# A change to a kernel

A Trainium2 kernel in Tile for eight cores. Each change is traced through the code before it is run; then its result is given, and at the end why.

## The inputs

From the reference program:

~~~python
D_MODEL = 1024
BATCH = 1
SEQ = 1024
DEPTH = 1
DEC_BATCH = 1
DEC_SEQ = 1024
PAST_LEN = 128
HEAD_DIM = 64
HEADS_PER_GROUP = 4
ATTN_PATTERNS = ((128, 1), (512, 4), (2048, 16))
N_ATTN_HEADS = HEADS_PER_GROUP * len(ATTN_PATTERNS)
ATTN_WIDTH = N_ATTN_HEADS * HEAD_DIM
ATTN_OUT_WIDTH = HEADS_PER_GROUP * HEAD_DIM
ROPE_DIM = HEAD_DIM // 4
ROPE_THETA = 500000.0
POOL_WINDOWS = (2, 4, 8, 16)
POOL_WIDTH = D_MODEL // 2
POOL_GROUP = POOL_WIDTH // len(POOL_WINDOWS)
IN_WIDTH = POOL_WIDTH + 3 * ATTN_WIDTH
D_FF = -(-8 * D_MODEL // (3 * 256)) * 256
BLOCK_Q = 64
NORM_EPS = 1e-6
kernel_name = "gated_pool_dilated_attn_encoder"
_drawn_inputs = setup_float32
def setup_float32(seed: int = 0) -> dict:
    key = jax.random.key(0)
    ks = jax.random.split(key, 18)
    f32 = jnp.float32
    def dense(k, shape, fan_in):
        return jax.random.normal(k, shape, f32) * (fan_in ** -0.5)
    def gain(k, shape):
        return 1.0 + 0.05 * jax.random.normal(k, shape, f32)
    return {
        "x_prompt": jax.random.normal(ks[0], (BATCH, SEQ, D_MODEL), f32),
        "x_sample": jax.random.normal(ks[1], (DEC_BATCH, DEC_SEQ, D_MODEL), f32),
        "norm_mix": gain(ks[2], (DEPTH, D_MODEL)),
        "w_in": dense(ks[3], (DEPTH, D_MODEL, IN_WIDTH), D_MODEL),
        "pool_maps": dense(ks[4], (DEPTH, len(POOL_WINDOWS), POOL_GROUP, POOL_GROUP), POOL_GROUP),
        "pool_scale": gain(ks[5], (DEPTH, POOL_WIDTH)),
        "w_up_pool": dense(ks[6], (DEPTH, POOL_WIDTH, D_MODEL), POOL_WIDTH),
        "w_up_attn": dense(ks[7], (DEPTH, ATTN_OUT_WIDTH, D_MODEL), ATTN_OUT_WIDTH),
        "w_gate": dense(ks[8], (DEPTH, D_MODEL, 2 * D_MODEL), D_MODEL),
        "b_gate": 0.02 * jax.random.normal(ks[9], (DEPTH, 2 * D_MODEL), f32),
        "w_out": dense(ks[10], (DEPTH, D_MODEL, D_MODEL), D_MODEL),
        "norm_ffn": gain(ks[11], (DEPTH, D_MODEL)),
        "w_ffn_gate": dense(ks[12], (DEPTH, D_MODEL, D_FF), D_MODEL),
        "w_ffn_up": dense(ks[13], (DEPTH, D_MODEL, D_FF), D_MODEL),
        "w_ffn_down": dense(ks[14], (DEPTH, D_FF, D_MODEL), D_FF),
        "norm_final": gain(ks[15], (D_MODEL,)),
    }
def setup_float32(seed=0):
    import zlib
    import numpy as np
    out = dict(_drawn_inputs(seed))
    spreads = {}
    factors = {'b_gate': 8.0}
    for name, (base, spread) in spreads.items():
        noise = np.random.default_rng([zlib.crc32(name.encode()), seed]).standard_normal(out[name].shape)
        drawn = base * np.exp(spread * noise) if base else spread * noise
        out[name] = __import__('jax').numpy.asarray(drawn.astype(out[name].dtype))
    for name, factor in factors.items():
        out[name] = (out[name] * factor).astype(out[name].dtype)
    return out
def setup_inputs():
    return {k: jnp.asarray(v).astype(jnp.bfloat16) for k, v in setup_float32(0).items()}
~~~

## The kernel

This version passes the check below.

~~~python
import numpy as np
import ml_dtypes
import concourse.bass as bass
from concourse import mybir
from concourse.kernels.custom_comms.mesh import tile_mesh_alltoall_device
from concourse.libnrt import PhysicalAddress, get_dma_mask_from_physical, logical_to_physical_core_id
BF = mybir.dt.bfloat16
F32 = mybir.dt.float32
ACT = mybir.ActivationFunctionType
ALU = mybir.AluOpType
GROUPS = [list(range(8))]
EPS = 1e-6
NEG = -1e30
def input_shard_spec():
    return {}
def _tables():
    half = 8
    inv = (500000.0 ** (-np.arange(half, dtype=np.float32) / half)).astype(np.float32)
    ang = np.arange(1024, dtype=np.float32)[:, None] * inv[None, :]
    cos, sin = np.cos(ang).T, np.sin(ang).T
    c = np.ones((128, 1024), np.float32)
    s = np.zeros((128, 1024), np.float32)
    rot = np.zeros((128, 128), np.float32)
    for b in (0, 64):
        c[b : b + 8] = cos
        c[b + 8 : b + 16] = cos
        s[b : b + 8] = sin
        s[b + 8 : b + 16] = sin
        for e in range(8):
            rot[b + e + 8, b + e] = -1.0
            rot[b + e, b + e + 8] = 1.0
    q = np.arange(128)[:, None]
    k = np.arange(256)[None, :]
    mid = np.where((k >= q) & (k <= q + 128), 0.0, NEG)
    first = np.where(np.abs(k - q) <= 64, 0.0, NEG)
    last = np.where(np.abs(k - 128 - q) <= 64, 0.0, NEG)
    k2 = np.arange(128)[None, :]
    m2 = np.where((q % 2) == (k2 % 2), 0.0, NEG)
    ident = np.eye(128)
    pos = np.arange(1024)
    icnt = np.zeros((4, 1024), np.float32)
    for i, w in enumerate((2, 4, 8, 16)):
        lo = np.clip(pos - w // 2, 0, 1024)
        hi = np.clip(pos + w // 2, 0, 1024)
        icnt[i] = 1.0 / (hi - lo).astype(np.float32)
    bf = ml_dtypes.bfloat16
    return (
        ident.astype(bf),
        np.concatenate([rot, mid, first, last, m2], axis=1).astype(bf),
        np.concatenate([c, s], axis=1).astype(bf),
        icnt,
    )
def kernel(tc, ins, outs):
    nc = tc.nc
    pid = nc.partition_id()
    E = mybir.EngineType
    with tc.manual_schedule(engines={E.PE, E.SP, E.Activation, E.DVE, E.Pool}):
        _body(tc, nc, pid, ins, outs)
def _body(tc, nc, pid, ins, outs):
    hh = pid & 3
    seq = pid >> 2
    idn_np, pack_np, cs_np, icnt_np = _tables()
    idn_d = nc.inline_tensor(idn_np)
    pack_d = nc.inline_tensor(pack_np)
    cs_d = nc.inline_tensor(cs_np)
    icnt_d = nc.inline_tensor(icnt_np)
    w_in = ins["w_in"][0]
    xs_d = (ins["x_prompt"][0], ins["x_sample"][0])
    with (
        tc.sbuf_pool(name="const", bufs=1) as cp,
        tc.sbuf_pool(name="act", bufs=1) as ap,
        tc.sbuf_pool(name="work", bufs=2) as wp,
        tc.sbuf_pool(name="wring", bufs=1) as rp,
        tc.tile_pool(name="dram", bufs=1, space=bass.MemoryType.DRAM) as dp,
        tc.psum_pool(name="ps", bufs=1) as pp,
    ):
        def bank(tag, dt=F32, shape=(128, 512)):
            return pp.tile(list(shape), dt, name="ps" + tag, tag=tag, bufs=2)
        def wtile(nm):
            return rp.tile([128, 4096], BF, name=nm, tag="wring", bufs=7)
        e_ctx = tc.sbuf_pool(name="early", bufs=1)
        ep = e_ctx.__enter__()
        warm = cp.tile([128, 1], F32, name="warm")
        nc.vector.memset(warm[:], 0.0)
        x_seq = [ep.tile([128, 2, 1024], BF, name=f"x_seq{i}", tag=f"X{i}") for i in range(4)]
        def load_x(i0):
            def pair(x):
                for i in (i0, i0 + 1):
                    nc.sync.dma_start(
                        x_seq[i][:], x[256 * i : 256 * i + 256, :].rearrange("(t p) f -> p t f", p=128)
                    )
            with tc.If(seq < 1) as arm:
                pair(xs_d[0])
            with arm.Else():
                pair(xs_d[1])
        load_x(0)
        wqkv = ep.tile([128, 8, 9, 64], BF, name="wqkv", tag="W")
        wq_src = w_in[:, 512:2816].rearrange(
            "(kt p) (t g hd e) -> p kt t g (hd e)", p=128, t=3, g=3, hd=4
        )
        col = hh * 64
        def wq_load(eng, sl, t, g):
            eng.dma_start(wqkv[:, :, sl, :], wq_src[:, :, t, g, bass.ds(col, 64)])
        idn = cp.tile([128, 128], BF, name="idn")
        nc.scalar.dma_start(idn[:], idn_d[:, :])
        ident = idn[:, 0:128]
        vrow = [cp.tile([n, 128], BF, name=f"vrow{n}") for n in (8, 24)]
        nc.scalar.dma_start(vrow[0][:], ins["norm_mix"][0].rearrange("(m p) -> m p", p=128))
        nc.scalar.activation(warm[:], warm[:], ACT.Exp)
        for g in range(3):
            wq_load(nc.sync, 6 + g, 2, g)
        nc.gpsimd.dma_start(vrow[1][0:8, :], ins["norm_ffn"][0].rearrange("(m p) -> m p", p=128))
        nc.gpsimd.dma_start(vrow[1][8:24, :], ins["b_gate"][0].rearrange("(m p) -> m p", p=128))
        load_x(2)
        wq_load(nc.sync, 2, 0, 2)
        wq_load(nc.sync, 3, 1, 2)
        pack = cp.tile([128, 1024], BF, name="pack")
        nc.sync.dma_start(pack[:], pack_d[:, :])
        rotm = pack[:, 0:128]
        m_mid, m_first, m_last = (pack[:, 128 + 256 * i : 384 + 256 * i] for i in range(3))
        m2 = pack[:, 896:1024]
        cs = ep.tile([128, 2048], BF, name="cs")
        nc.sync.dma_start(cs[:], cs_d[:, :])
        wq_load(nc.sync, 0, 0, 0)
        wq_load(nc.sync, 1, 0, 1)
        wq_load(nc.sync, 4, 1, 0)
        wq_load(nc.sync, 5, 1, 1)
        xo = ap.tile([128, 2, 1024], BF, name="xo")
        for a in range(2):
            nc.sync.dma_start(xo[:, a, :], xs_d[a][bass.ds(pid * 128, 128), :])
        wpool = ep.tile([128, 8, 128], BF, name="wpool")
        nc.sync.dma_start(
            wpool[:],
            w_in.rearrange("(kt p) c -> p kt c", p=128)[:, :, bass.ds(hh * 128, 128)],
        )
        icnt = ep.tile([128, 1024], F32, name="icnt")
        nc.sync.dma_start(icnt[:], icnt_d[bass.ds(hh, 1), :].partition_broadcast(128))
        pmap = ep.tile([128, 128], BF, name="pmap")
        nc.sync.dma_start(
            pmap[:],
            ins["pool_maps"][0].rearrange("g c d -> (g c) d")[bass.ds(hh * 128, 128), :],
        )
        pscale = cp.tile([128, 1], BF, name="pscale")
        nc.sync.dma_start(
            pscale[:], ins["pool_scale"].rearrange("o (c u) -> (o c) u", u=1)[bass.ds(hh * 128, 128), :]
        )
        wg_src = ins["w_gate"][0].rearrange("(kt p) c -> p kt c", p=128)
        wg, wo = [], []
        def load_wg(i):
            t = wtile("wg")
            nc.sync.dma_start(
                t[:].rearrange("p (kt c) -> p kt c", kt=8), wg_src[:, :, 512 * i : 512 * i + 512]
            )
            wg.append(t)
        wo_src = ins["w_out"][0].rearrange("(kt p) c -> p kt c", p=128)
        def load_wo(i):
            t = wtile("wo")
            nc.sync.dma_start(
                t[:].rearrange("p (kt c) -> p kt c", kt=8), wo_src[:, :, 512 * i : 512 * i + 512]
            )
            wo.append(t)
        wua = ap.tile([128, 2, 1024], BF, name="wua")
        gfin = cp.tile([128, 1024], BF, name="gfin")
        load_wg(0)
        load_wg(1)
        neghalf = cp.tile([128, 1], F32, name="neghalf")
        nc.gpsimd.memset(neghalf[:], -0.5)
        def rstd(ss_ap):
            v = wp.tile([128, 1], F32, name="rv", tag="rv", bufs=4)
            r = wp.tile([128, 1], F32, name="rr", tag="rr", bufs=4)
            nc.gpsimd.tensor_scalar(v[:], ss_ap, 1.0 / 1024, EPS, op0=ALU.mult, op1=ALU.add)
            nc.gpsimd.tensor_tensor(r[:], v[:], neghalf[:], op=ALU.pow)
            return r
        def sumsq(x_ap, dst):
            junk = wp.tile([128, 1024], BF, name="junk", tag="junk", bufs=2)
            nc.scalar.activation(junk[:, 0 : x_ap.shape[1]], x_ap, ACT.Square, accum_out=dst)
        def diag_of(r):
            d = wp.tile([128, 128], BF, name="diag", tag="diag", bufs=5)
            nc.vector.tensor_scalar(d[:], ident, r[:], None, op0=ALU.mult)
            return d
        def scaled_T(x_ap, d, gT, dst):
            for q in range(2):
                ps = bank("A", F32, (128, 4, 128))
                for kt in range(4):
                    c0 = 128 * (4 * q + kt)
                    nc.tensor.matmul(ps[:, kt, :], lhsT=x_ap[:, c0 : c0 + 128], rhs=d[:], start=True, stop=True)
                nc.vector.tensor_tensor(
                    dst[:, 4 * q : 4 * q + 4, :], ps[:],
                    gT[:, 4 * q : 4 * q + 4].unsqueeze(2).to_broadcast([128, 4, 128]), op=ALU.mult,
                )
        hT = ep.tile([128, 8, 1024], BF, name="hT")
        hO = ap.tile([128, 8, 256], BF, name="hO")
        vtok = ep.tile([128, 8, 3, 64], BF, name="vtok")
        vd = dp.tile([1024, 3, 64], BF, name="vd")
        ss_all = cp.tile([128, 12], F32, name="ss_all")
        gv = cp.tile([128, 32], F32, name="gv")
        gmT, gfT = gv[:, 0:8], gv[:, 8:16]
        bgh = gv[:, 16:32]
        q01 = ep.tile([128, 1024], BF, name="q01")
        k01 = ep.tile([128, 1024], BF, name="k01")
        q2 = ep.tile([64, 1024], BF, name="q2")
        k2 = ep.tile([64, 1024], BF, name="k2")
        def norm_start(i):
            src = x_seq[i // 2][:, i % 2, :] if i < 8 else xo[:, i - 8, :]
            sumsq(src, ss_all[:, i : i + 1])
            return src, diag_of(rstd(ss_all[:, i : i + 1]))
        def vproj(i):
            pv = bank("B")
            for kt in range(8):
                nc.tensor.matmul(
                    pv[:, 0:192], lhsT=hT[:, kt, i * 128 : i * 128 + 128], rhs=wqkv[:, kt, 6:9, :],
                    start=kt == 0, stop=kt == 7,
                )
            nc.scalar.copy(vtok[:, i], pv[:, 0:192].rearrange("p (g e) -> p g e", g=3))
        rope_pending = []
        def qk_mm(hf, c):
            s0 = (0, 4, 2)[c]
            sl = slice(512 * hf, 512 * hf + 512)
            ps = bank("M")
            for kt in range(8):
                nc.tensor.matmul(
                    ps[:], lhsT=wqkv[:, kt, s0 : s0 + 2, :].rearrange("p a e -> p (a e)"), rhs=hT[:, kt, sl],
                    start=kt == 0, stop=kt == 7,
                )
            qb = ep.tile([128, 512], BF, name="qb", tag="qb", bufs=2)
            nc.scalar.copy(qb[:], ps[:])
            rope_pending.append((hf, c, qb))
        def rope():
            hf, c, qb = rope_pending.pop(0)
            sl = slice(512 * hf, 512 * hf + 512)
            pr = bank("C")
            nc.tensor.matmul(pr[:], lhsT=rotm, rhs=qb[:], start=True, stop=True)
            t1 = ep.tile([128, 512], BF, name="t1", tag="t1", bufs=2)
            t2 = ep.tile([128, 512], BF, name="t2", tag="t2", bufs=2)
            nc.vector.tensor_tensor(t1[:], qb[:], cs[:, sl], op=ALU.mult)
            nc.vector.tensor_tensor(t2[:], pr[:], cs[:, 1024 + 512 * hf : 1536 + 512 * hf], op=ALU.mult)
            if c == 2:
                nc.vector.tensor_tensor(q2[:, sl], t1[0:64], t2[0:64], op=ALU.add)
                nc.vector.tensor_tensor(k2[:, sl], t1[64:128], t2[64:128], op=ALU.add)
            else:
                nc.vector.tensor_tensor((q01, k01)[c][:, sl], t1[:], t2[:], op=ALU.add)
        vflat = vd[:].rearrange("n g e -> n (g e)")
        def vstore(hf):
            nc.sync.dma_start(
                vflat[512 * hf : 512 * hf + 512, :].rearrange("(t p) c -> p t c", p=128),
                vtok[:, 4 * hf : 4 * hf + 4].rearrange("p t g e -> p t (g e)"),
            )
        ones = ep.tile([128, 512], BF, name="ones")
        nc.gpsimd.memset(ones[:], 1.0)
        st = [norm_start(i) for i in range(4)]
        gps = bank("B", BF, (128, 1024))
        nc.tensor.transpose(gps[:, 0:8], vrow[0][:], ident[0:8, 0:8])
        nc.vector.tensor_copy(gmT, gps[:, 0:8])
        after = {
            5: [lambda: qk_mm(0, 2)],
            6: [rope, lambda: qk_mm(0, 0)],
            7: [rope, lambda: qk_mm(0, 1)],
        }
        for i in range(8):
            src, d = st.pop(0)
            scaled_T(src, d, gmT, hT[:, :, i * 128 : i * 128 + 128])
            if i + 4 < 10:
                st.append(norm_start(i + 4))
            if i > 0:
                vproj(i - 1)
            if i == 4:
                vstore(0)
                load_wg(2)
            for fn in after.get(i, ()):
                fn()
        gps = bank("A", BF, (128, 1024))
        nc.tensor.transpose(gps[:, 0:24], vrow[1][:], ident[0:24, 0:24])
        nc.vector.tensor_copy(gfT, gps[:, 0:8])
        nc.vector.tensor_scalar(bgh, gps[:, 8:24], 0.5, None, op0=ALU.mult)
        vproj(7)
        vstore(1)
        v0 = ep.tile([128, 7, 64], BF, name="v0")
        nc.gpsimd.tensor_copy(v0[0:64], vtok[64:128, 0:7, 0, :])
        nc.gpsimd.tensor_copy(v0[64:128], vtok[0:64, 1:8, 0, :])
        v2 = ep.tile([128, 8, 64], BF, name="v2")
        nc.sync.dma_start(v2[:], vd[:, 2, :].rearrange("(i c) e -> i c e", c=8))
        v1 = ep.tile([128, 4, 2, 64], BF, name="v1")
        for b in range(2):
            nc.sync.dma_start(
                v1[:, :, b, :], vd[512 * b : 512 * b + 512, 1, :].rearrange("(p r) e -> p r e", r=4)
            )
        load_wg(3)
        wup = wtile("wup")
        nc.sync.dma_start(
            wup[:].rearrange("p (kt c) -> p kt c", kt=4),
            ins["w_up_pool"][0].rearrange("(kt p) c -> p kt c", p=128),
        )
        nc.sync.dma_start(wua[:], ins["w_up_attn"][0].rearrange("(kt p) c -> p kt c", p=128))
        load_wo(0)
        load_wo(1)
        nc.sync.dma_start(gfin[:], ins["norm_final"][:].unsqueeze(0).partition_broadcast(128))
        qk_mm(1, 2)
        rope()
        src, d = st.pop(0)
        scaled_T(src, d, gmT, hO[:, :, 0:128])
        qk_mm(1, 0)
        rope()
        src, d = st.pop(0)
        scaled_T(src, d, gmT, hO[:, :, 128:256])
        qk_mm(1, 1)
        u = ep.tile([128, 1024], F32, name="u", tag="X1")
        cum = ep.tile([128, 1048], F32, name="cum", tag="X0")
        nc.vector.memset(cum[:, 0:9], 0.0)
        pscale_f = cp.tile([128, 1], F32, name="pscale_f")
        nc.vector.tensor_copy(pscale_f[:], pscale[:])
        def pool_mm(hf):
            ps = bank("M")
            for kt in range(8):
                nc.tensor.matmul(
                    ps[:], lhsT=wpool[:, kt, :], rhs=hT[:, kt, 512 * hf : 512 * hf + 512],
                    start=kt == 0, stop=kt == 7,
                )
            nc.scalar.copy(u[:, 512 * hf : 512 * hf + 512], ps[:])
        def pool_scan(hf):
            nc.vector.tensor_tensor_scan(
                cum[:, 9 + 512 * hf : 521 + 512 * hf], ones[:], u[:, 512 * hf : 512 * hf + 512],
                initial=0.0 if hf == 0 else cum[:, 520:521], op0=ALU.mult, op1=ALU.add,
            )
        pool_mm(0)
        rope()
        rope()
        pool_mm(1)
        w2 = nc.s_assert_within(
            ((hh & 1) + 1) * (((hh >> 1) * 3) + 1), 1, 8,
            skip_runtime_bounds_check_because="a power of two picked by two bits of the core index",
        )
        w2c = nc.s_assert_within(8 - w2, 0, 7, skip_runtime_bounds_check_because="w2 is 1 to 8")
        df = ep.tile([128, 1024], F32, name="df", tag="X2")
        pooled = ep.tile([128, 1024], BF, name="pooled")
        def pool_tail():
            nc.vector.tensor_copy(cum[:, 1033:1041], cum[:, 1032:1033].to_broadcast([128, 8]))
        def pool_diff(hf):
            sl = slice(512 * hf, 512 * hf + 512)
            nc.vector.tensor_tensor(
                df[:, sl], cum[:, bass.ds(w2 + (8 + 512 * hf), 512)], cum[:, bass.ds(w2c + 512 * hf, 512)],
                op=ALU.subtract,
            )
        def pool_mean(hf):
            sl = slice(512 * hf, 512 * hf + 512)
            nc.vector.tensor_tensor(df[:, sl], df[:, sl], icnt[:, sl], op=ALU.mult)
        def pool_sub(hf):
            sl = slice(512 * hf, 512 * hf + 512)
            nc.vector.tensor_tensor(pooled[:, sl], df[:, sl], u[:, sl], op=ALU.subtract)
        mixp = ep.tile([128, 8, 128], BF, name="mixp")
        def pool_map(hf):
            ps = bank("M")
            nc.tensor.matmul(ps[:], lhsT=pmap[:], rhs=pooled[:, 512 * hf : 512 * hf + 512], start=True, stop=True)
            nc.scalar.activation(
                mixp[:, 4 * hf : 4 * hf + 4, :].rearrange("p t c -> p (t c)"), ps[:], ACT.Copy, scale=pscale_f[:]
            )
        th = ap.tile([128, 16, 256], BF, name="th")
        ga = ap.tile([128, 8, 256], BF, name="ga")
        pmx = ap.tile([128, 8, 128], BF, name="pmx")
        def gate(m):
            wv = wg[m // 4][:].rearrange("p (kt c) -> p kt c", kt=8)
            ps = bank("M")
            for kt in range(8):
                nc.tensor.matmul(
                    ps[:, 0:256], lhsT=wv[:, kt, 128 * (m % 4) : 128 * (m % 4) + 128], rhs=hO[:, kt, :],
                    start=kt == 0, stop=kt == 7,
                )
            nc.scalar.activation(th[:, m, :], ps[:, 0:256], ACT.Tanh, bias=bgh[:, m : m + 1], scale=0.5)
        def a_up(m):
            wupv = wup[:].rearrange("p (kt c) -> p kt c", kt=4)
            pmv = pmx[:].rearrange("p (a g) t -> p g a t", a=2)
            ps = bank("MC"[m % 2])
            for kt in range(4):
                nc.tensor.matmul(
                    ps[:, 0:256], lhsT=wupv[:, kt, 128 * m : 128 * m + 128], rhs=pmv[:, kt],
                    start=kt == 0, stop=kt == 3,
                )
            nc.vector.scalar_tensor_tensor(
                ga[:, m, :], th[:, m, :], 1.0, ps[:, 0:256], op0=ALU.add, op1=ALU.mult
            )
        og = [ep.tile([128, 8, 66], F32, name=f"og{g}") for g in range(3)]
        jobs = []
        q2v = q2[:].rearrange("e (i c) -> e c i", c=8)
        k2v = k2[:].rearrange("e (i c) -> e c i", c=8)
        for c in range(8):
            jobs.append((2, c, q2v[:, c], k2v[:, c], m2, [v2[:, c, :]]))
        q1v = q01[64:128, :].rearrange("e (j r) -> e r j", r=4)
        k1v = k01[64:128, :].rearrange("e (j r) -> e r j", r=4)
        for r in range(4):
            for b in range(2):
                jobs.append(
                    (1, r * 2 + b, q1v[:, r, 128 * b : 128 * b + 128], k1v[:, r, :], (m_first, m_last)[b],
                     [v1[:, r, 0, :], v1[:, r, 1, :]])
                )
        for i in range(8):
            q_ap = q01[0:64, 128 * i : 128 * i + 128]
            if i == 0:
                jobs.append((0, i, q_ap, k01[0:64, 0:256], m_first, [vtok[:, 0, 0, :], vtok[:, 1, 0, :]]))
            elif i == 7:
                jobs.append((0, i, q_ap, k01[0:64, 768:1024], m_last, [vtok[:, 6, 0, :], vtok[:, 7, 0, :]]))
            else:
                jobs.append(
                    (0, i, q_ap, k01[0:64, 128 * i - 64 : 128 * i + 192], m_mid, [v0[:, i - 1, :], v0[:, i, :]])
                )
        pes, pTs = {}, {}
        po_now = [None]
        def at_S(j):
            g, t, q_ap, k_ap, mask, _ = jobs[j]
            n = mask.shape[1]
            ps = bank("B")
            nc.tensor.matmul(ps[:, 0:n], lhsT=q_ap, rhs=k_ap, start=True, stop=True)
            sm = ep.tile([128, 256], F32, name="sm", tag="sm", bufs=3)
            nm = og[g][:, t, 65:66]
            nc.vector.tensor_tensor_reduce(
                sm[:, 0:n], ps[:, 0:n], mask, scale=-0.125, scalar=1e38, op0=ALU.add, op1=ALU.min, accum_out=nm
            )
            pe = ep.tile([128, 256], BF, name="pe", tag="pe", bufs=3)
            nc.scalar.activation(
                pe[:, 0:n], sm[:, 0:n], ACT.Exp, bias=nm, scale=-1.0, accum_out=og[g][:, t, 64:65]
            )
            pes[j] = pe
        def at_T(j):
            n = len(jobs[j][5])
            pe = pes.pop(j)
            tp = bank("A", BF, (128, 8, 128))
            for i in range(n):
                nc.tensor.transpose(tp[:, i, :], pe[:, 128 * i : 128 * i + 128], ident)
            pT = ep.tile([128, 2, 128], BF, name="pT", tag="pT", bufs=3)
            nc.vector.tensor_copy(pT[:, 0:n, :], tp[:, 0:n, :])
            pTs[j] = pT
        def at_AV(j):
            g, t, _, _, _, vs = jobs[j]
            pT = pTs.pop(j)
            if j % 4 == 0:
                po_now[0] = bank("C", F32, (128, 4, 64))
            po = po_now[0]
            for i, v in enumerate(vs):
                nc.tensor.matmul(po[:, j % 4, :], lhsT=pT[:, i, :], rhs=v, start=i == 0, stop=i == len(vs) - 1)
            if j % 4 == 3:
                nc.scalar.copy(og[g][:, t - 3 : t + 1, 0:64], po[:])
        scr = [None, dp.tile([1024, 66], F32, name="scr1"), dp.tile([1024, 66], F32, name="scr2")]
        tg = [og[0], ep.tile([128, 8, 66], F32, name="t1g"), ep.tile([128, 8, 66], F32, name="t2g")]
        def to_tokens(g):
            if g == 2:
                nc.sync.dma_start(scr[2][:].rearrange("(i c) e -> i c e", c=8), og[2][:])
            else:
                s1v = scr[1][:].rearrange("(b p r) e -> p r b e", b=2, r=4)
                o1v = og[1][:].rearrange("p (r b) e -> p r b e", b=2)
                for b in range(2):
                    nc.sync.dma_start(s1v[:, :, b, :], o1v[:, :, b, :])
            nc.sync.dma_start(tg[g][:], scr[g][:].rearrange("(t p) e -> p t e", p=128))
        m12 = ep.tile([128, 8, 66], F32, name="m12")
        def combine(xs, out_nm, out_den, out_o, n, last):
            V = nc.vector
            w = wp.tile([128, 2, 8], F32, name="cw", tag="cw", bufs=3)
            dd = wp.tile([128, 2, 8], F32, name="cd", tag="cd", bufs=3)
            big = ep.tile([128, 2, 8, 64], F32, name="big", tag="big", bufs=2)
            def weights():
                V.tensor_tensor(out_nm, xs[0][2], xs[1][2], op=ALU.min)
                for i in range(2):
                    V.tensor_tensor(w[:, i, 0:n], out_nm, xs[i][2], op=ALU.subtract)
                nc.scalar.activation(w[:, :, 0:n], w[:, :, 0:n], ACT.Exp)
            def den():
                for i in range(2):
                    V.tensor_tensor(dd[:, i, 0:n], w[:, i, 0:n], xs[i][1], op=ALU.mult)
                V.tensor_tensor(out_den, dd[:, 0, 0:n], dd[:, 1, 0:n], op=ALU.add)
                if last:
                    V.reciprocal(out_den, out_den)
                    for i in range(2):
                        V.tensor_tensor(w[:, i, 0:n], w[:, i, 0:n], out_den, op=ALU.mult)
            def scale(i):
                V.tensor_tensor(
                    big[:, i, 0:n], xs[i][0], w[:, i, 0:n].unsqueeze(2).to_broadcast([128, n, 64]), op=ALU.mult
                )
            def add():
                V.tensor_tensor(out_o, big[:, 0, 0:n], big[:, 1, 0:n], op=ALU.add)
            return [weights, den, lambda: scale(0), lambda: scale(1), add]
        def parts_of(t, lo, hi):
            return (t[:, lo:hi, 0:64], t[:, lo:hi, 64], t[:, lo:hi, 65])
        mrg = ep.tile([128, 8, 64], BF, name="mrg")
        fin = ep.tile([128, 2, 8], F32, name="fin")
        def pre_merge():
            return combine(
                [parts_of(tg[1], 0, 8), parts_of(tg[2], 0, 8)],
                m12[:, :, 65], m12[:, :, 64], m12[:, :, 0:64], 8, False,
            )
        def merge(hf):
            lo, hi = 4 * hf, 4 * hf + 4
            return combine(
                [parts_of(tg[0], lo, hi), parts_of(m12, lo, hi)],
                fin[:, 0, lo:hi], fin[:, 1, lo:hi], mrg[:, lo:hi, :], 4, True,
            )
        fg_src = ins["w_ffn_gate"][0].rearrange("(kt p) c -> p kt c", p=128)
        fu_src = ins["w_ffn_up"][0].rearrange("(kt p) c -> p kt c", p=128)
        fgu = []
        def load_fgu(j):
            t = wtile("fgu")
            tv = t[:].rearrange("p (u kt c) -> p u kt c", u=2, kt=8)
            first = nc.sync.dma_start(tv[:, 0], fg_src[:, :, 256 * j : 256 * j + 256])
            nc.sync.dma_start(tv[:, 1], fu_src[:, :, 256 * j : 256 * j + 256])
            fgu.append(tv)
            return first
        def a2a_pool():
            tile_mesh_alltoall_device(tc, pmx[:], mixp[:], replica_groups=GROUPS)
        NJ = len(jobs)
        side = {
            1: [lambda: pool_scan(0)],
            2: [lambda: pool_scan(1)],
            3: [pool_tail, lambda: pool_diff(0)],
            4: [lambda: pool_mean(0)],
            5: [lambda: pool_sub(0)],
            6: [lambda: pool_diff(1)],
            7: [lambda: pool_mean(1)],
            8: [lambda: pool_sub(1)],
            9: [lambda: pool_map(0), lambda: pool_map(1), a2a_pool],
            10: [lambda: to_tokens(2), lambda: load_fgu(0)],
            18: [lambda: to_tokens(1), lambda: load_fgu(1)],
        }
        pm = pre_merge()
        for k in range(5):
            side[22 + k] = [pm[k]]
        gates = list(range(16))
        for j in range(NJ + 3):
            if j < NJ:
                at_S(j)
            if 0 <= j - 2 < NJ:
                at_T(j - 2)
            if 0 <= j - 3 < NJ:
                at_AV(j - 3)
            if j != 9 and j % 2 == 0 and len(gates) > 2 or j % 6 == 1:
                gate(gates.pop(0))
            for fn in side.get(j, ()):
                fn()
            if j == NJ + 2:
                m0, m1 = merge(0), merge(1)
                for fn in m0:
                    fn()
        while gates:
            gate(gates.pop(0))
        for fn in m1:
            fn()
        mrv = ap.tile([128, 8, 64], BF, name="mrv")
        tile_mesh_alltoall_device(tc, mrv[:], mrg[:], replica_groups=GROUPS)
        e_ctx.__exit__(None, None, None)
        l_ctx = tc.sbuf_pool(name="late", bufs=1, reuse_waits="tile")
        lp = l_ctx.__enter__()
        fd_src = ins["w_ffn_down"][0].rearrange("(ft p) c -> p ft c", p=128)
        fd = []
        for m in range(8):
            a_up(m)
        mT = ap.tile([128, 2, 256], BF, name="mT")
        tp = bank("A", BF, (128, 8, 128))
        for a in range(2):
            for kt in range(2):
                nc.tensor.transpose(
                    tp[:, kt * 2 + a, :],
                    mrv[:, 4 * a + 2 * kt : 4 * a + 2 * kt + 2, :].rearrange("p s e -> p (s e)"),
                    ident,
                )
        mT_copy = nc.vector.tensor_copy(mT[:].rearrange("p k t -> p (k t)"), tp[:, 0:4, :].rearrange("p a t -> p (a t)"))
        for j in range(2, 11):
            first = load_fgu(j)
            if j == 2:
                tc.add_manual_dep(
                    first.ins, mT_copy.ins.name,
                    mybir.DependencyInfo(mybir.DependencyClass.Sync, mybir.DependencyReason.DATA),
                    reason="the exchange goes first on the DMA engines",
                )
        for j in range(6):
            n = 4 if j < 5 else 2
            t = lp.tile([128, n, 1024], BF, name=f"fd{j}")
            nc.sync.dma_start(t[:], fd_src[:, 4 * j : 4 * j + n, :])
            fd.append(t)
        mixT = lp.tile([128, 8, 256], BF, name="mixT")
        for m in range(8):
            ps = bank("MC"[m % 2])
            for kt in range(2):
                nc.tensor.matmul(
                    ps[:, 0:256], lhsT=wua[:, kt, 128 * m : 128 * m + 128], rhs=mT[:, kt, :],
                    start=kt == 0, stop=kt == 1,
                )
            gb = wp.tile([128, 256], BF, name="gb", tag="gb", bufs=3)
            nc.vector.scalar_tensor_tensor(
                gb[:], th[:, 8 + m, :], 1.0, ps[:, 0:256], op0=ALU.add, op1=ALU.mult
            )
            nc.vector.tensor_tensor(mixT[:, m, :], gb[:], ga[:, m, :], op=ALU.add)
        x2 = lp.tile([128, 2, 1024], F32, name="x2")
        x2b = lp.tile([128, 2, 1024], BF, name="x2b")
        h2T = lp.tile([128, 8, 256], BF, name="h2T")
        sf = cp.tile([128, 2, 3], F32, name="sf")
        dg = []
        def w_out(a, hf, kts, ps):
            wv = wo[hf][:].rearrange("p (kt c) -> p kt c", kt=8)
            for kt in kts:
                nc.tensor.matmul(
                    ps[:], lhsT=mixT[:, kt, 128 * a : 128 * a + 128], rhs=wv[:, kt, :],
                    start=kt == 0, stop=kt == 7,
                )
        def resid(a, hf, ps):
            sl = slice(512 * hf, 512 * hf + 512)
            for dst in (x2b, x2):
                nc.vector.scalar_tensor_tensor(
                    dst[:, a, sl], ps[:], 0.5, xo[:, a, sl], op0=ALU.mult, op1=ALU.add
                )
            sumsq(x2b[:, a, sl], sf[:, a, hf : hf + 1])
        def norm2(a):
            nc.gpsimd.tensor_tensor(sf[:, a, 2:3], sf[:, a, 0:1], sf[:, a, 1:2], op=ALU.add)
            dg.append(diag_of(rstd(sf[:, a, 2:3])))
        for hf in range(2):
            ps = bank("MC"[hf])
            w_out(0, hf, range(8), ps)
            resid(0, hf, ps)
        norm2(0)
        ps = bank("M")
        w_out(1, 0, range(8), ps)
        resid(1, 0, ps)
        ps = bank("C")
        w_out(1, 1, range(4), ps)
        scaled_T(x2b[:, 0, :], dg[0], gfT, h2T[:, :, 0:128])
        w_out(1, 1, range(4, 8), ps)
        resid(1, 1, ps)
        norm2(1)
        actT = lp.tile([128, 22, 256], BF, name="actT")
        def ffn_block(f, t0, t1):
            n = t1 - t0
            tv = fgu[f // 2]
            cl = slice(128 * (f % 2), 128 * (f % 2) + 128)
            pg = bank("MC"[f % 2])
            for w in range(2):
                for kt in range(8):
                    nc.tensor.matmul(
                        pg[:, 256 * w : 256 * w + n], lhsT=tv[:, w, kt, cl], rhs=h2T[:, kt, t0:t1],
                        start=kt == 0, stop=kt == 7,
                    )
            sg = wp.tile([128, 256], BF, name="sg", tag="sg", bufs=3)
            nc.scalar.activation(sg[:, 0:n], pg[:, 0:n], ACT.Silu)
            nc.vector.tensor_tensor(actT[:, f, t0:t1], pg[:, 256 : 256 + n], sg[:, 0:n], op=ALU.mult)
        for f in range(4):
            if f == 3:
                scaled_T(x2b[:, 1, :], dg[1], gfT, h2T[:, :, 128:256])
            ffn_block(f, 0, 128)
        for f in range(4):
            ffn_block(f, 128, 256)
        for f in range(4, 22):
            ffn_block(f, 0, 256)
        evs = [wtile("every")[:].rearrange("p (r f) -> p r f", r=8) for _ in range(4)]
        def gather_to_first(cc, a, y):
            got = cc.sems[a]
            for arm in tc.SwitchCoreId([mybir.EngineType.Pool], n=256):
                lg, node = arm.logical, arm.node_id_4
                rank = lg % 8
                phys = [logical_to_physical_core_id(lg - rank + r, node, trn_type="TRN2") for r in range(8)]
                masks = [get_dma_mask_from_physical(phys[r], phys[0]) for r in range(8)]
                to = PhysicalAddress.from_phys(phys[0], node_id=node)
                for hf in range(2):
                    cc.remote_dma(
                        evs[2 * a + hf][:, rank, :], y[:, 512 * hf : 512 * hf + 512],
                        remote_sem=got, pid=to.pnc, routing_id=to.rid, dma_engine_mask=masks[rank],
                    )
                if rank == 0:
                    n = sum(bin(m).count("1") for m in masks)
                    cc.wait_inc(got, 2 * n, acquire=evs[2 * a : 2 * a + 2])
            for hf in range(2):
                nc.sync.dma_start(
                    outs[a][0].rearrange("(r p) f -> p r f", p=128)[:, :, 512 * hf : 512 * hf + 512],
                    evs[2 * a + hf], cond=pid < 1, bounds_check="skip_entire_dma",
                )
        def down(cc, a, cuts):
            x3 = lp.tile([128, 1024], F32, name="x3", tag="x3", bufs=1)
            xg = lp.tile([128, 1024], F32, name="xg", tag="xg", bufs=1)
            y = wp.tile([128, 1024], BF, name="y", tag="y", bufs=2)
            s3 = wp.tile([128, 4], F32, name="s3", tag="s3", bufs=2)
            for i, (c0, c1) in enumerate(cuts):
                sl = slice(c0, c1)
                ps = bank("MC"[i % 2])
                for f in range(22):
                    nc.tensor.matmul(
                        ps[:, 0 : c1 - c0], lhsT=actT[:, f, 128 * a : 128 * a + 128], rhs=fd[f // 4][:, f % 4, sl],
                        start=f == 0, stop=f == 21,
                    )
                nc.vector.tensor_tensor(x3[:, sl], ps[:, 0 : c1 - c0], x2[:, a, sl], op=ALU.add)
                sumsq(x3[:, sl], s3[:, i : i + 1])
                nc.vector.tensor_tensor(xg[:, sl], x3[:, sl], gfin[:, sl], op=ALU.mult)
                if i:
                    nc.vector.tensor_tensor(s3[:, i : i + 1], s3[:, i - 1 : i], s3[:, i : i + 1], op=ALU.add)
            r = rstd(s3[:, len(cuts) - 1 : len(cuts)])
            nc.scalar.activation(y[:, 0:512], xg[:, 0:512], ACT.Copy, scale=r[:])
            nc.vector.tensor_scalar(y[:, 512:1024], xg[:, 512:1024], r[:], None, op0=ALU.mult)
            gather_to_first(cc, a, y)
        with tc.collective(replica_groups=GROUPS, sems=2, shared_outs=evs) as cc:
            down(cc, 0, [(0, 512), (512, 1024)])
            down(cc, 1, [(0, 512), (512, 768), (768, 1024)])
        l_ctx.__exit__(None, None, None)
~~~

## The check

Each version is built for the chip and then run in the instruction-level simulator with its race detector on. The run must end, and the outputs must be finite and agree with the reference within bounds. A version can fail by a data race, a semaphore race, a deadlock, NaN or inf, wrong values, a read of memory that it has not written, or a refusal by the build. The simulator fills memory that was never written with NaN and refuses most reads of bytes that still belong to an earlier tile. Tile gives a tile its slot at its first write; tiles of one tag take their slots in the order in which the code first writes them, while other ready work may be reordered; a deadlock over slots is found when the kernel is built.

## Change 1, to the kernel above

~~~diff
--- before.py
+++ after.py
@@ -82,6 +82,8 @@
         ep = e_ctx.__enter__()
         warm = cp.tile([128, 1], F32, name="warm")
         nc.vector.memset(warm[:], 0.0)
+        wz = cp.tile([128, 512], BF, name="wz")
+        nc.vector.memset(wz[:], 0.0)
         x_seq = [ep.tile([128, 2, 1024], BF, name=f"x_seq{i}", tag=f"X{i}") for i in range(4)]
         def load_x(i0):
             def pair(x):
@@ -248,6 +250,9 @@
         ones = ep.tile([128, 512], BF, name="ones")
         nc.gpsimd.memset(ones[:], 1.0)
         st = [norm_start(i) for i in range(4)]
+        wps = bank("M")
+        for _ in range(14):
+            nc.tensor.matmul(wps[:], lhsT=wz[:, 0:128], rhs=wz[:], start=True, stop=True)
         gps = bank("B", BF, (128, 1024))
         nc.tensor.transpose(gps[:, 0:8], vrow[0][:], ident[0:8, 0:8])
         nc.vector.tensor_copy(gmT, gps[:, 0:8])
@@ -374,10 +379,12 @@
                     ps[:, 0:256], lhsT=wupv[:, kt, 128 * m : 128 * m + 128], rhs=pmv[:, kt],
                     start=kt == 0, stop=kt == 3,
                 )
-            nc.vector.scalar_tensor_tensor(
-                ga[:, m, :], th[:, m, :], 1.0, ps[:, 0:256], op0=ALU.add, op1=ALU.mult
-            )
-        og = [ep.tile([128, 8, 66], F32, name=f"og{g}") for g in range(3)]
+            a_sb = wp.tile([128, 256], BF, name="a_sb", tag="a_sb", bufs=3)
+            nc.scalar.copy(a_sb[:], ps[:, 0:256])
+            nc.gpsimd.tensor_scalar(ga[:, m, :], th[:, m, :], 1.0, None, op0=ALU.add)
+            nc.gpsimd.tensor_tensor(ga[:, m, :], ga[:, m, :], a_sb[:], op=ALU.mult)
+        prt = ep.tile([128, 4, 8, 66], F32, name="prt")
+        og = [prt[:, 0], *(ep.tile([128, 8, 66], F32, name=f"og{g}")[:] for g in (1, 2))]
         jobs = []
         q2v = q2[:].rearrange("e (i c) -> e c i", c=8)
         k2v = k2[:].rearrange("e (i c) -> e c i", c=8)
@@ -421,9 +428,9 @@
         def at_T(j):
             n = len(jobs[j][5])
             pe = pes.pop(j)
-            tp = bank("A", BF, (128, 8, 128))
+            tp = bank("A", F32, (128, 4, 128))
             for i in range(n):
-                nc.tensor.transpose(tp[:, i, :], pe[:, 128 * i : 128 * i + 128], ident)
+                nc.tensor.matmul(tp[:, i, :], lhsT=pe[:, 128 * i : 128 * i + 128], rhs=ident, start=True, stop=True)
             pT = ep.tile([128, 2, 128], BF, name="pT", tag="pT", bufs=3)
             nc.vector.tensor_copy(pT[:, 0:n, :], tp[:, 0:n, :])
             pTs[j] = pT
@@ -438,57 +445,52 @@
             if j % 4 == 3:
                 nc.scalar.copy(og[g][:, t - 3 : t + 1, 0:64], po[:])
         scr = [None, dp.tile([1024, 66], F32, name="scr1"), dp.tile([1024, 66], F32, name="scr2")]
-        tg = [og[0], ep.tile([128, 8, 66], F32, name="t1g"), ep.tile([128, 8, 66], F32, name="t2g")]
+        tg = [og[0], prt[:, 3], prt[:, 1]]
         def to_tokens(g):
             if g == 2:
-                nc.sync.dma_start(scr[2][:].rearrange("(i c) e -> i c e", c=8), og[2][:])
+                nc.sync.dma_start(scr[2][:].rearrange("(i c) e -> i c e", c=8), og[2])
             else:
                 s1v = scr[1][:].rearrange("(b p r) e -> p r b e", b=2, r=4)
-                o1v = og[1][:].rearrange("p (r b) e -> p r b e", b=2)
+                o1v = og[1].rearrange("p (r b) e -> p r b e", b=2)
                 for b in range(2):
                     nc.sync.dma_start(s1v[:, :, b, :], o1v[:, :, b, :])
-            nc.sync.dma_start(tg[g][:], scr[g][:].rearrange("(t p) e -> p t e", p=128))
-        m12 = ep.tile([128, 8, 66], F32, name="m12")
-        def combine(xs, out_nm, out_den, out_o, n, last):
+            nc.sync.dma_start(tg[g], scr[g][:].rearrange("(t p) e -> p t e", p=128))
+        mrg = ep.tile([128, 8, 64], BF, name="mrg")
+        def combine(s0, lo, hi, last):
             V = nc.vector
+            n = hi - lo
+            pair = prt[:, s0 : s0 + 2, lo:hi]
+            out = prt[:, 2, lo:hi]
             w = wp.tile([128, 2, 8], F32, name="cw", tag="cw", bufs=3)
             dd = wp.tile([128, 2, 8], F32, name="cd", tag="cd", bufs=3)
+            mx = wp.tile([128, 8], F32, name="cm", tag="cm", bufs=3)
             big = ep.tile([128, 2, 8, 64], F32, name="big", tag="big", bufs=2)
             def weights():
-                V.tensor_tensor(out_nm, xs[0][2], xs[1][2], op=ALU.min)
-                for i in range(2):
-                    V.tensor_tensor(w[:, i, 0:n], out_nm, xs[i][2], op=ALU.subtract)
+                nm = mx[:, 0:n] if last else out[:, :, 65]
+                V.tensor_tensor(nm, pair[:, 0, :, 65], pair[:, 1, :, 65], op=ALU.min)
+                V.tensor_tensor(
+                    w[:, :, 0:n], nm.unsqueeze(1).to_broadcast([128, 2, n]), pair[:, :, :, 65], op=ALU.subtract
+                )
                 nc.scalar.activation(w[:, :, 0:n], w[:, :, 0:n], ACT.Exp)
             def den():
-                for i in range(2):
-                    V.tensor_tensor(dd[:, i, 0:n], w[:, i, 0:n], xs[i][1], op=ALU.mult)
-                V.tensor_tensor(out_den, dd[:, 0, 0:n], dd[:, 1, 0:n], op=ALU.add)
+                V.tensor_tensor(dd[:, :, 0:n], w[:, :, 0:n], pair[:, :, :, 64], op=ALU.mult)
+                dsum = mx[:, 0:n] if last else out[:, :, 64]
+                V.tensor_tensor(dsum, dd[:, 0, 0:n], dd[:, 1, 0:n], op=ALU.add)
                 if last:
-                    V.reciprocal(out_den, out_den)
-                    for i in range(2):
-                        V.tensor_tensor(w[:, i, 0:n], w[:, i, 0:n], out_den, op=ALU.mult)
-            def scale(i):
+                    V.reciprocal(dsum, dsum)
+                    V.tensor_tensor(
+                        w[:, :, 0:n], w[:, :, 0:n], dsum.unsqueeze(1).to_broadcast([128, 2, n]), op=ALU.mult
+                    )
+            def scale():
                 V.tensor_tensor(
-                    big[:, i, 0:n], xs[i][0], w[:, i, 0:n].unsqueeze(2).to_broadcast([128, n, 64]), op=ALU.mult
+                    big[:, :, 0:n], pair[:, :, :, 0:64],
+                    w[:, :, 0:n].unsqueeze(3).to_broadcast([128, 2, n, 64]), op=ALU.mult,
                 )
             def add():
-                V.tensor_tensor(out_o, big[:, 0, 0:n], big[:, 1, 0:n], op=ALU.add)
-            return [weights, den, lambda: scale(0), lambda: scale(1), add]
-        def parts_of(t, lo, hi):
-            return (t[:, lo:hi, 0:64], t[:, lo:hi, 64], t[:, lo:hi, 65])
-        mrg = ep.tile([128, 8, 64], BF, name="mrg")
-        fin = ep.tile([128, 2, 8], F32, name="fin")
-        def pre_merge():
-            return combine(
-                [parts_of(tg[1], 0, 8), parts_of(tg[2], 0, 8)],
-                m12[:, :, 65], m12[:, :, 64], m12[:, :, 0:64], 8, False,
-            )
-        def merge(hf):
-            lo, hi = 4 * hf, 4 * hf + 4
-            return combine(
-                [parts_of(tg[0], lo, hi), parts_of(m12, lo, hi)],
-                fin[:, 0, lo:hi], fin[:, 1, lo:hi], mrg[:, lo:hi, :], 4, True,
-            )
+                V.tensor_tensor(
+                    mrg[:, lo:hi] if last else out[:, :, 0:64], big[:, 0, 0:n], big[:, 1, 0:n], op=ALU.add
+                )
+            return [weights, den, scale, add]
         fg_src = ins["w_ffn_gate"][0].rearrange("(kt p) c -> p kt c", p=128)
         fu_src = ins["w_ffn_up"][0].rearrange("(kt p) c -> p kt c", p=128)
         fgu = []
@@ -515,10 +517,10 @@
             10: [lambda: to_tokens(2), lambda: load_fgu(0)],
             18: [lambda: to_tokens(1), lambda: load_fgu(1)],
         }
-        pm = pre_merge()
-        for k in range(5):
-            side[22 + k] = [pm[k]]
+        for k, fn in enumerate(combine(0, 0, 4, False)):
+            side[23 + k] = [fn]
         gates = list(range(16))
+        gate_at = {1, 4, 6, 9, 11, 13, 15, 18, 19, 21, 23, 25}
         for j in range(NJ + 3):
             if j < NJ:
                 at_S(j)
@@ -526,17 +528,11 @@
                 at_T(j - 2)
             if 0 <= j - 3 < NJ:
                 at_AV(j - 3)
-            if j != 9 and j % 2 == 0 and len(gates) > 2 or j % 6 == 1:
+            if j in gate_at:
                 gate(gates.pop(0))
             for fn in side.get(j, ()):
                 fn()
-            if j == NJ + 2:
-                m0, m1 = merge(0), merge(1)
-                for fn in m0:
-                    fn()
-        while gates:
-            gate(gates.pop(0))
-        for fn in m1:
+        for fn in (*combine(0, 4, 8, False), *combine(2, 0, 8, True)):
             fn()
         mrv = ap.tile([128, 8, 64], BF, name="mrv")
         tile_mesh_alltoall_device(tc, mrv[:], mrg[:], replica_groups=GROUPS)
@@ -545,6 +541,8 @@
         lp = l_ctx.__enter__()
         fd_src = ins["w_ffn_down"][0].rearrange("(ft p) c -> p ft c", p=128)
         fd = []
+        while gates:
+            gate(gates.pop(0))
         for m in range(8):
             a_up(m)
         mT = ap.tile([128, 2, 256], BF, name="mT")
@@ -582,7 +580,7 @@
             nc.vector.scalar_tensor_tensor(
                 gb[:], th[:, 8 + m, :], 1.0, ps[:, 0:256], op0=ALU.add, op1=ALU.mult
             )
-            nc.vector.tensor_tensor(mixT[:, m, :], gb[:], ga[:, m, :], op=ALU.add)
+            (nc.gpsimd if m % 2 else nc.vector).tensor_tensor(mixT[:, m, :], gb[:], ga[:, m, :], op=ALU.add)
         x2 = lp.tile([128, 2, 1024], F32, name="x2")
         x2b = lp.tile([128, 2, 1024], BF, name="x2b")
         h2T = lp.tile([128, 8, 256], BF, name="h2T")
@@ -643,32 +641,34 @@
         for f in range(4, 22):
             ffn_block(f, 0, 256)
         evs = [wtile("every")[:].rearrange("p (r f) -> p r f", r=8) for _ in range(4)]
-        def gather_to_first(cc, a, y):
-            got = cc.sems[a]
+        rall = cp.tile([128, 8], F32, name="rall")
+        nc.vector.memset(rall[:], 0.0)
+        def to_first(cc, got, pieces, total=0, acquire=()):
+            n_all = 0
             for arm in tc.SwitchCoreId([mybir.EngineType.Pool], n=256):
                 lg, node = arm.logical, arm.node_id_4
                 rank = lg % 8
                 phys = [logical_to_physical_core_id(lg - rank + r, node, trn_type="TRN2") for r in range(8)]
                 masks = [get_dma_mask_from_physical(phys[r], phys[0]) for r in range(8)]
                 to = PhysicalAddress.from_phys(phys[0], node_id=node)
-                for hf in range(2):
+                for dst, src in pieces:
                     cc.remote_dma(
-                        evs[2 * a + hf][:, rank, :], y[:, 512 * hf : 512 * hf + 512],
-                        remote_sem=got, pid=to.pnc, routing_id=to.rid, dma_engine_mask=masks[rank],
+                        dst(rank), src, remote_sem=got, pid=to.pnc, routing_id=to.rid, dma_engine_mask=masks[rank]
                     )
-                if rank == 0:
-                    n = sum(bin(m).count("1") for m in masks)
-                    cc.wait_inc(got, 2 * n, acquire=evs[2 * a : 2 * a + 2])
-            for hf in range(2):
-                nc.sync.dma_start(
-                    outs[a][0].rearrange("(r p) f -> p r f", p=128)[:, :, 512 * hf : 512 * hf + 512],
-                    evs[2 * a + hf], cond=pid < 1, bounds_check="skip_entire_dma",
-                )
+                n_all = len(pieces) * sum(bin(m).count("1") for m in masks)
+                if rank == 0 and acquire:
+                    cc.wait_inc(got, total + n_all, acquire=acquire)
+            return total + n_all
+        def store(a, hf, r0, r1):
+            nc.sync.dma_start(
+                outs[a][0].rearrange("(r p) f -> p r f", p=128)[:, r0:r1, 512 * hf : 512 * hf + 512],
+                evs[2 * a + hf][:, r0:r1, :], cond=pid < 1, bounds_check="skip_entire_dma",
+            )
         def down(cc, a, cuts):
             x3 = lp.tile([128, 1024], F32, name="x3", tag="x3", bufs=1)
-            xg = lp.tile([128, 1024], F32, name="xg", tag="xg", bufs=1)
-            y = wp.tile([128, 1024], BF, name="y", tag="y", bufs=2)
+            xg = lp.tile([128, 1024], BF if a else F32, name=f"xg{a}")
             s3 = wp.tile([128, 4], F32, name="s3", tag="s3", bufs=2)
+            total = 0
             for i, (c0, c1) in enumerate(cuts):
                 sl = slice(c0, c1)
                 ps = bank("MC"[i % 2])
@@ -682,11 +682,37 @@
                 nc.vector.tensor_tensor(xg[:, sl], x3[:, sl], gfin[:, sl], op=ALU.mult)
                 if i:
                     nc.vector.tensor_tensor(s3[:, i : i + 1], s3[:, i - 1 : i], s3[:, i : i + 1], op=ALU.add)
+                if a:
+                    ev, d0 = evs[2 * a + c0 // 512], c0 % 512
+                    total = to_first(
+                        cc, cc.sems[1], [(lambda r: ev[:, r, d0 : d0 + c1 - c0], xg[:, sl])], total
+                    )
             r = rstd(s3[:, len(cuts) - 1 : len(cuts)])
-            nc.scalar.activation(y[:, 0:512], xg[:, 0:512], ACT.Copy, scale=r[:])
-            nc.vector.tensor_scalar(y[:, 512:1024], xg[:, 512:1024], r[:], None, op0=ALU.mult)
-            gather_to_first(cc, a, y)
-        with tc.collective(replica_groups=GROUPS, sems=2, shared_outs=evs) as cc:
+            if a == 0:
+                y = wp.tile([128, 1024], BF, name="y", tag="y", bufs=1)
+                nc.scalar.activation(y[:, 0:512], xg[:, 0:512], ACT.Copy, scale=r[:])
+                nc.vector.tensor_scalar(y[:, 512:1024], xg[:, 512:1024], r[:], None, op0=ALU.mult)
+                to_first(
+                    cc, cc.sems[0],
+                    [(lambda k, hf=hf: evs[hf][:, k, :], y[:, 512 * hf : 512 * hf + 512]) for hf in range(2)],
+                    0, evs[0:2],
+                )
+                for hf in range(2):
+                    store(0, hf, 0, 8)
+                return
+            to_first(
+                cc, cc.sems[1], [(lambda k: rall[:, k : k + 1], r[:])], total, [*evs[2:4], rall[:]]
+            )
+            for r0 in (0, 4):
+                for hf in range(2):
+                    for k in range(r0, r0 + 4):
+                        ev = evs[2 + hf][:, k, :]
+                        if k % 4 == 3:
+                            nc.scalar.activation(ev, ev, ACT.Copy, scale=rall[:, k : k + 1])
+                        else:
+                            nc.vector.tensor_scalar(ev, ev, rall[:, k : k + 1], None, op0=ALU.mult)
+                    store(1, hf, r0, r0 + 4)
+        with tc.collective(replica_groups=GROUPS, sems=2, shared_outs=[*evs, rall[:]]) as cc:
             down(cc, 0, [(0, 512), (512, 1024)])
             down(cc, 1, [(0, 512), (512, 768), (768, 1024)])
         l_ctx.__exit__(None, None, None)
~~~

### Trace

1. The hunks, in order.
 - `wz`: [128,512] BF in `cp`, zeroed on VectorE.
 - `wps`: 14 matmuls into tag M.
 - `a_up`: PSUM goes through ScalarE to `a_sb`, then two GpSimd operations on `ga`.
 - `prt` [128,4,8,66] replaces `og[0]`, `t1g`, `t2g` and `m12`.
 - `at_T`: an identity matmul into an F32 bank A.
 - `combine`: rewritten over `prt` slots, with tags cw, cd, cm, big.
 - `side` moves to 23..26; `gate_at` has 12 entries; the leftover gates move below the second all-to-all.
 - `mixT`: odd m goes to GpSimd.
 - `rall`: [128,8] F32, zeroed and shared.
 - `to_first`, `store`, `down`: the a=1 half sends unscaled BF pieces plus `r`, and scales at the receiver.

2. Warm-up. `wz` is written in full by its memset before the matmuls read [128,128] and [128,512]. Each output is 512 fp32, one 2 KiB bank, with `start=True`. Nobody reads `wps`, and its slot frees after the last matmul. Nothing is left open.

3. `a_up`. Can GpSimd run it? It reads `th`, `ga` and `a_sb`, all in SBUF; the PSUM read stays on `nc.scalar.copy(a_sb[:], ps[:, 0:256])`. The second GpSimd operation reads the `ga` row the first wrote, on the same partitions and under a Tile dependency. `a_sb` has three buffers: trip m=3 waits for the multiply of m=0, which is issued earlier. Closed.

4. `at_T`. With `(128, 4, 128)` F32 the tile is 4·128·4 = 2048 B, exactly a bank. For n=2, the second `start=True` clears bits but not data, by the PSUM page of the Trainium skill, and neither block accumulates. `pe.T @ ident` reproduces the bf16 values exactly. The copy reads `0:n` only, so columns n..3 are never read.

5. Merge order. `tg = [og[0], prt[:, 3], prt[:, 1]]`: slot 0 is group 0, slot 1 group 2, slot 3 group 1, slot 2 the partial result.
 - Group 0 jobs are 16..23. Jobs 16..19 finish AV at j=22, where `nc.scalar.copy(og[g][:, t - 3 : t + 1, 0:64], po[:])` runs for t=3; columns 64 and 65 come from `at_S`. `combine(0, 0, 4, False)` starts at j=23.
 - Slot 1 is loaded from side 10, after job 7's AV at j=10. Slot 3 is loaded from side 18, after job 15's AV at j=18.
 - After the loop, `combine(0, 4, 8, False)` fills slot 2 rows 4..7 and `combine(2, 0, 8, True)` reads slots 2 and 3, rows 0..7.
 Every byte read has a writer.

6. Shapes in `combine`. `pair[:, :, :, 0:64]` has free dims [2,n,64] with element steps 528, 66, 1. `w` is broadcast to the same shape and `big[:, :, 0:n]` matches: three free dims, within the three-pattern 3-D layout the skill names. `nm` at step 66 broadcasts to [128,2,n]. When `last` is set, `nm` is consumed before `dsum` overwrites `mx`. `cw` is written three times for three slots, and the third `big` waits for the first, already consumed. In the non-last calls `mx` is neither written nor read.

7. Gates. The 12 indices 1,4,6,9,11,13,15,18,19,21,23,25 run gates 0..11; gates 12..15 run before `a_up(0)`. `a_up` needs `th` 0..7, and `th[:, 8 + m]` is read later still. The ring releases `wg[3]` after gate 15, which precedes the load of `fgu(3)` in code. No wait on these gates points backwards. `hO`, `bgh` and `th` are outside the closed early pool.

8. Space. `prt` is 4·2112 B, equal to the four tiles removed. New: 1024 (`wz`), 1536 (`a_sb`), 32 (`rall`), 96 (`cm`), 2048 (second `xg`); given back: 2048 (`y`) and 64 (`fin`). Growth is under 3 KiB; the total cannot be formed simply from here.

9. Semaphores. For a=0 there are two pieces, so the wait is 2·Σ popcount, as before. For a=1 the `total` grows 1n, 2n, 3n through the cuts, and the `r` send makes 4n, with one wait on `sems[1]` at 4n. Partial counts meet no wait. The lambdas over `ev` and `d0` are called at once, so late binding is harmless.

10. `rall` zeroing against remote writes. The memset stands before `tc.collective(... shared_outs=[*evs, rall[:]])`, so declared sharing covers it as it covers `evs`. Each sender writes its own column k. On cores 1..7, which receive nothing, the zeros are what `rall` holds.

11. Who writes `evs[2]` and `evs[3]` on cores 1..7? The sends go to `phys[0]` only: `pid=to.pnc`. The earlier code read `evs` only through a DMA with `cond=pid < 1`, so other cores skipped it. `store` keeps that condition. The new scaling does not have it: `nc.vector.tensor_scalar(ev, ev, rall[:, k : k + 1], None, op0=ALU.mult)` and the `k % 4 == 3` activation lie outside `tc.SwitchCoreId`, so all eight cores run them.

12. What those bytes hold there. The ring tiles in write order are four `wg`, `wup`, two `wo`, eleven `fgu` (indices 0..17), then `evs` 18..21. With seven slots, `evs[2]` at index 20 takes slot 6 and `evs[3]` at index 21 takes slot 0. Their last owners are `fgu[6]` (13) and `fgu[7]` (14). On core 1 no instruction or arriving DMA writes these slots under the name `every` before the read at k=0. `rall` was given zeros for this case; `evs` was given nothing. Multiplying by zero does not remove the read.

13. Does declaring `shared_outs` count as a write? The printed lines do not show that it does; it names destinations. The check refuses most reads of bytes still belonging to an earlier tile, so cores 1..7 likely meet the refusal in the a=1 tail. Core 0 alone has all eight ranks' data.

14. Weighing. Steps 2 to 10 close. Steps 11 to 13 leave one fault, the same on every schedule: an unconditional read of unfilled receive buffers on seven cores. The doubt is whether the collective hands ownership of those slots to `evs` on every core, in which case stale finite weights are scaled by zero and never stored. The forecast is a refused read of another tile's data.

Verdict before the run: it reads memory that it has not written, or goes out of bounds (chance of passing: 42 in 100).

### Result

The version read memory that it had not written, or went out of bounds.

~~~text
concourse.bass_interp.WorkerFailure: Worker process crashed during simulation: 2 (exit code 1), 3 (exit code 1), 6 (exit code 1), 7 (exit code 1), 8 (exit code 1)
Worker 2 raised RuntimeError: Attempt to read data for sbuf tensor every_2020 (id: 278) accessed memory that's potentially conflicting with
- fgu_1327 (line 80, id: 215)
(The other workers' errors are in this exception's `raised`, and on stderr.)
~~~

## Trying a fix

Steps 11 to 13 found this. Worker 2's line 80 and id 215 are `fgu_1327`, the earlier tile; `every_2020`, id 278, is the receive buffer being scaled. A repair can give `evs[2:4]` a local first write everywhere, before sharing, as `rall` has.

~~~diff
--- before.py
+++ after.py
@@ -644,4 +644,6 @@
         rall = cp.tile([128, 8], F32, name="rall")
         nc.vector.memset(rall[:], 0.0)
+        for ev in evs[2:4]:
+            nc.vector.memset(ev, 0.0)
         def to_first(cc, got, pieces, total=0, acquire=()):
             n_all = 0
~~~

Both scaled buffers now hold zeros on every core before the collective shares them, so cores 1 to 7 scale written bytes. The two tiles take their ring slots ahead of `evs[0:2]`, identically on all cores, after uses issued earlier; no space is added. The risk is a race between the zeroing and arriving pieces, should sharing not order them as it does for `rall`, or a rounding fault hidden until now. Both seem less likely than a pass. Chance of passing: 80 in 100.

The patched version passed the check.

The run confirms that the zeroing before `tc.collective` raises no race and that the values agree; the patched version was not run on a chip. The patch quiets the check: cores 1 to 7 still scale bytes that nobody uses. It gives up no part of the change, but adds two VectorE memsets on every core, core 0 included. Another place to mend is the scaling itself, kept to core 0 under `pid < 1`; no run tested that.

## Why change 1 failed

The deciding rule comes from the check: most reads of bytes that still belong to an earlier tile are refused, this one among them. `wait_inc` could not help: it orders this core's later accesses to the acquired buffers behind a count and fills nothing. Before the change, `evs` was read only by DMAs with `cond=pid < 1`, which protected it.

On a chip the code points to no harm (not run): `store` keeps that condition, so the seven cores' scaled bytes are discarded, and their scaling follows, on VectorE and ScalarE, work that depends on the finished FFN.

The trace in hindsight. The forecast was right, by the right cause. Steps 11 and 12 decided it, and both hold on that point. Recounted: gates 12 plus 4, AV ends at j = 10, 18 and 22, growth 2624 B, ring 7 + 11 + 4 = 22 tiles. The result settles the doubt of steps 13 and 14: declaring `shared_outs` gives no ownership to a core that nothing writes. Step 12's slot numbers 6 and 0, with `fgu[6]` and `fgu[7]`, assume plain rotation, which the message neither confirms nor denies. In the patched version `evs[2:4]` are written first of the four, so that numbering no longer applies. Step 13's "cores 1..7" is seen only in part: the message lists five crashed workers, prints the refusal for worker 2 alone, and does not show how the other three ended.

To carry over. When a change adds compute on a buffer that remote sends fill, check that every core running that compute has the buffer written, not only the core that receives; a conditional DMA that used to be the only reader may have hidden the gap.
